# A change to a kernel

A Trainium2 kernel in raw Bass. Each change is traced through the code before it is run; then its result is given, and at the end why.

## The inputs

From the reference program:

~~~python
D_MODEL = 2048
BATCH = 1
SEQ = 256
DEPTH = 2
PLE_DIM = 256
POOL_EXPAND = 2
E_POOL = POOL_EXPAND * D_MODEL
POOL_WINDOWS = (2, 4, 8, 16)
N_POOL_GROUPS = len(POOL_WINDOWS)
G_POOL = E_POOL // N_POOL_GROUPS
N_HEADS = D_MODEL // 128
Q_RANK = 512
KV_RANK = 512
NOPE_DIM = 128
ROPE_DIM = 64
V_DIM = 128
QK_DIM = NOPE_DIM + ROPE_DIM
E_MLA = N_HEADS * V_DIM
ROPE_THETA = 10000.0
Q_BLOCK = 128
SM_SCALE = QK_DIM ** -0.5
NEG_INF = -1e30
EPS = 1e-6
N_POOL_LAYERS = (DEPTH + 1) // 2
N_MLA_LAYERS = DEPTH // 2
MLA_IN_DIM = Q_RANK + KV_RANK + ROPE_DIM + E_MLA
DEPTH_2 = 1
MEM_LEN = 256
HEAD_DIM = 64
A_WIDTH = 3 * D_MODEL // 8
A_HEADS = A_WIDTH // HEAD_DIM
A_PATTERNS = ((128, 1), (512, 4), (2048, 16))
B_WIDTH = D_MODEL // 4
B_HEADS = B_WIDTH // HEAD_DIM
BLOCK_Q = 128
C_HEADS = 4
C_VW = 3 * D_MODEL // 8
C_DV = C_VW // C_HEADS
C_DK = C_DV // 2
C_KW = C_HEADS * C_DK
C_GATE_RANK = 16
C_GATE_TAU = 16.0
C_CHUNK = 64
MIX_WIDTH = A_WIDTH + B_WIDTH + C_VW
def setup_inputs(seed=0):
    out = dict(first_inputs(seed))
    for name, value in second_inputs(seed + 1).items():
        if name != "x":
            out[name + "_2"] = value
    return out
def setup_inputs(seed=0):
    import zlib
    import numpy as np
    out = dict(_drawn_inputs(seed))
    spreads = {}
    factors = {'pool_scale': 2.949,
     'mla_q_norm': 4.87,
     'mla_kv_norm': 3.716,
     'ple_norm': 8.0,
     'mem_norm_2': 8.0,
     'f_bias_2': 64.0,
     'c_gate_b_2': 7.554,
     'c_norm_2': 5.779,
     'norm_cross_2': 8.0,
     'conv_b_2': 38.233,
     'norm_ffn_2': 8.0}
    for name, (base, spread) in spreads.items():
        noise = np.random.default_rng([zlib.crc32(name.encode()), seed]).standard_normal(out[name].shape)
        drawn = base * np.exp(spread * noise) if base else spread * noise
        out[name] = __import__('jax').numpy.asarray(drawn.astype(out[name].dtype))
    for name, factor in factors.items():
        out[name] = (out[name] * factor).astype(out[name].dtype)
    return out
~~~

## The kernel

This version passes the check below. Parts that the changes do not touch are left out, as marked.

~~~python
import math
from collections import namedtuple
from contextlib import ExitStack, contextmanager
import numpy as np
import concourse.bass as bass
from concourse import mybir
F32, F32R, I32 = mybir.dt.float32, mybir.dt.float32r, mybir.dt.int32
ACT = mybir.ActivationFunctionType
ALU = mybir.AluOpType
AXX = mybir.AxisListType.X
D = 2048
T = 256
# ... lines 13 to 17 left out
HEADS = 16
Q_RANK = KV_RANK = 512
NOPE, ROPE, VD = 128, 64, 128
A_W, B_W, C_KW, C_VW = 768, 512, 384, 768
A_H, B_H, C_H, C_DK, C_DV = 12, 8, 4, 96, 192
Z_W = 3 * A_W + 3 * B_W + B_H + 2 * C_KW + 2 * C_VW + 16
# ... lines 24 to 26 left out
Z_QC = Z_FL + B_H
# ... lines 28 to 35 left out
MIN_W = (Q_RANK + KV_RANK + ROPE + D) // 7
# ... lines 37 to 41 left out
LINEARS = [("pool", 160, 24), ("pool_out", 64, 4), ("proj0", 4, 4), ("gate0", 32, 4), ("mla_in", 56, 7), ("uq", 12, 6),
           ("ukv", 16, 8), ("mla_out", 32, 4), ("proj1", 4, 4), ("gate1", 32, 4), ("ckv", 16, 2), ("z", 104, 13),
# ... lines 44 to 54 left out
def shape_constants():
# ... lines 56 to 90 left out
    freq = (10000.0 ** (-np.arange(0, ROPE, 2, dtype=np.float32) / np.float32(ROPE))).astype(np.float32)
    return {"ident": ident, "flip": np.ascontiguousarray(ident[::-1]), "band": band.reshape(128, 4 * 384), "causal": causal, "rel": rel, "decay": decay,
            "masks": masks, "trio": trio, "freq": freq[None, :],
            "ones": np.ones((1, B_H * T), np.float32)}
Attention = namedtuple("Attention", "name heads d dv keys0")
class Tally:
    def __init__(self):
        self.n, self.reg, self.per = {}, None, {}
    def at(self, name, k=0):
        v = self.n.get(name, 0) + k
        return self.reg * self.per[name] + v if self.reg is not None and self.per.get(name) else v
# ... lines 102 to 104 left out
    def loop(self, reg, turns, **per):
        begin = dict(self.n)
        self.reg, self.per = reg, per
# ... lines 108 to 112 left out
        self.reg, self.per = None, {}
# ... lines 114 to 118 left out
def build(nc, a, out):
# ... lines 120 to 122 left out
    def S(name):
        if name not in sems:
            sems[name] = ctx.enter_context(nc.semaphore(name))
        return sems[name]
    base = (nc.sbuf_base + 63) // 64 * 64
    limit = nc.sbuf_usable_end
    def at(name, off, shape, dt=F32):
        size = int(np.prod(shape[1:])) * 4
        assert base + off + size <= limit, (name, base + off + size - limit)
        return nc.alloc_sbuf_tensor_at(name, shape, dt, offset=base + off)[:]
# ... lines 133 to 145 left out
    sums = fixed("square_sums", [128, 16, 2, 4])
    ms = fixed("mean_square", [128, 16, 2])
    rt = fixed("root", [128, 16, 2])
    rstd = fixed("rstd", [128, 16, 2])
    rc_cos = fixed("rope_cos", [128, 2, 32])
    rc_sin = fixed("rope_sin", [128, 2, 32])
    A0 = pos[0]
    def arena(name, off, shape, dt=F32):
        return at(name, A0 + off, shape, dt)
    xh = arena("x_hi", 0, [128, KT, T], F32R)
    xl = arena("x_lo", 16384, [128, KT, T], F32R)
    rows = arena("gain_rows", 32768, [128, 4, 128])
    hsq = arena("x_squares", 71680, [128, 2, D])
    y32 = arena("pool_y", 32768, [128, 32, T])
    band = arena("band", 65536, [128, 4, 384])
    ut = arena("u_tokens", 71680, [128, 2, 1024])
    sg = arena("silu_gate", 79872, [128, 2, 1024])
    plh = arena("pooled_hi", 88064, [128, 8, T], F32R)
    pll = arena("pooled_lo", 96256, [128, 8, T], F32R)
    mxs = arena("mixed_gated", 104448, [128, 2, 2, 512])
    yh = arena("pool_y_hi", 0, [128, 32, T], F32R)
    yl = arena("pool_y_lo", 32768, [128, 32, T], F32R)
    outt = arena("mixer_out", 65536, [128, 2, D])
    proj = arena("ple_proj", 81920, [128, 2, D])
    pgain = arena("post_gain", 98304, [128, D])
    sig = arena("ple_gate", 106496, [128, 2, 2, 512])
    ptok = arena("ple_tokens", 116736, [128, 2, 256])
    ph = arena("ple_hi", 118784, [128, 2, T], F32R)
# ... lines 174 to 180 stand in the diff
    qlh = arena("q_lat_hi", 83456, [128, 4, T], F32R)
    qll = arena("q_lat_lo", 87552, [128, 4, T], F32R)
    klh = arena("kv_lat_hi", 8192, [128, 4, T], F32R)
    kll = arena("kv_lat_lo", 12288, [128, 4, T], F32R)
    krope = [arena(f"k_rope{n}", 91648 + 256 * n, [128, 2, 32]) for n in range(4)]
    ra = arena("rope_a", 16384, [128, 2, HEADS, 32])
    rb = arena("rope_b", 20480, [128, 2, HEADS, 32])
    rc_ = arena("rope_c", 24576, [128, 2, HEADS, 32])
    rd = arena("rope_d", 28672, [128, 2, HEADS, 32])
    posi = arena("positions", 112640, [128, 2], I32)
    posf = arena("positions_f", 112672, [128, 2])
    freqs = arena("rope_freq", 112704, [128, 32])
    ang = arena("angle", 112896, [128, 2, 32])
    turns_ = arena("angle_turns", 113152, [128, 2, 32])
    red = arena("angle_reduced", 113408, [128, 2, 32])
    MLA_STAGE = [32768, 35328, 37888, 118784]
# ... lines 197 to 204 stand in the diff
    psm = arena("prob_sum", 30752, [128, 4, 2])
    prc = arena("prob_scale", 30784, [128, 4, 2])
    KVM = 115456 - 512
    memt = arena("mem_tokens", 32768, [128, 2, D])
    kvm = arena("mem_kv", KVM, [128, 2, 1024])
    relb = arena("rel_bias", 32768, [128, A_H, T])
    Z0 = 32768 + A_H * T * 4
    z = arena("z", Z0, [128, 2, Z_W])
    MIX0 = Z0 + 2 * Z_W * 4
    mix = arena("mixed", MIX0, [128, 2, D])
    hyb_stage = [MIX0 + 4 * (A_W + B_W) + 1024 * j for j in range(3)] + [MIX0 + 4 * D + 4 * (A_W + B_W)]
    SQ["a"] = SQ["b"] = [arena(f"hybrid_q_staged{j}", hyb_stage[j], [128, 2, 64]) for j in range(4)]
    SK["a"] = SK["b"] = [arena(f"hybrid_k_staged{j}", hyb_stage[j] + 512, [128, 2, 64]) for j in range(4)]
    lgd = arena("log_decay", 110784, [128, 2, 392])
    la = arena("gate_abs", MIX0, [128, 2, 392])
    lm = arena("gate_min", MIX0 + 3136, [128, 2, 392])
    glt = arena("gl_T", MIX0 + 6272, [17, T])
    w2a = arena("gate_w2", MIX0 + 7296, [17, C_KW])
    trio = arena("running_sum", MIX0 + 8832, [128, 256])
    relone = arena("rel_onehot", MIX0 + 9856, [33, 384])
    relrow = arena("rel_rows", MIX0 + 11392, [A_H, 384])
    flip = arena("flip", MIX0 + 12928, [128, 128])
    reltab = arena("rel_table", MIX0 + 13440, [33, A_H])
# ... lines 228 to 235 stand in the diff
    assert 4096 + 9 * 512 <= 3 * A_W * 4 and 4096 + C_DV * 4 <= 3 * A_W * 4
    gq = arena("gla_q_T", 0, [96, C_H, T])
    gk = arena("gla_k_T", 4096, [96, C_H, T])
    ge = [arena(f"gla_decay{n}", o, [96, C_H, T]) for n, o in enumerate((8192, 26624))]
    gqs = [arena(f"gla_q_decayed{n}", o, [96, C_H, T]) for n, o in enumerate((12288, 32768))]
    gks = [arena(f"gla_k_decayed{n}", o, [96, C_H, T]) for n, o in enumerate((16384, 36864))]
    gat = arena("gla_attn", 20480, [128, 3, C_H, 128])
    oc = arena("gla_out", 40960, [128, 2, C_H, C_DV])
    osq = arena("gla_squares", 32768, [128, 2, C_H, C_DV])
    cst = arena("gla_stats", 47104, [128, 3, 8])
    cqt = arena("cross_q", 32768, [128, 2, 512])
    cot = arena("cross_out", 36864, [128, 2, 512])
    fy = arena("ffn_y", 32768, [128, FKT, T])
    fgs = arena("ffn_gate", 109568, [128, 2, 512])
    fvs = arena("ffn_val", 113664, [128, 2, 512])
    fcv = arena("ffn_conv", 117760, [128, 4, T])
    fyl = arena("ffn_y_lo", 32768, [128, FKT, T], F32R)
    fyh = arena("ffn_y_hi", 76800, [128, FKT, T], F32R)
    fgain = arena("final_gain", 0, [128, D])
    fout = arena("final_out", 8192, [128, 2, D])
    ps = ctx.enter_context(nc.psum_tensor("ps", [128, 8, 512], F32))[:]
    def MM(s, tt):
        return ps[:, 2 * s + tt, :]
    def TB(b):
        return ps[:, 4 + b, :]
    rel_scratch = nc.dram_tensor("rel_scratch", (A_H, 384), F32, kind="Internal").ap()
    def weights(ap):
        return ap.rearrange("(k p) n -> p k n", p=128)
# ... lines 264 to 278 left out
    def products(eng, linear, more=0):
        eng.wait_ge(S("w_used"), UNITS_END[linear] + RING + more)
# ... lines 281 to 295 left out
    AT = {"mla": 0, "a": 16, "b": 28, "cross": 36, "end": 40}
    def heads_done(eng, before):
        eng.wait_ge(S("at_done"), AT[before] + 4)
# ... lines 299 to 309 left out
    MLA = Attention("mla", HEADS, NOPE, VD, 128)
    DILATED = Attention("a", A_H, 64, 64, 128)
    FORGETTING = Attention("b", B_H, 64, 64, 128)
    CROSS = Attention("cross", 4, 128, 128, 256)
    def over_heads(eng, t, parts, step, behind=0, **per_turn):
        before = None
# ... lines 316 to 331 left out
    def _(sp):
        t = Tally()
        def unit(src, kts, width):
            slot = t.n.get("unit", 0) % RAW
            sp.wait_ge(S("w_lo"), t.at("unit", 1))
            if t.reg is not None:
                sp.sem_inc(S("units_begun"), 1)
            n = len(kts) * width
            dst = raw[:, slot, 0:n].rearrange("p (k n) -> p k n", n=width)
            sp.dma_start(dst, src).then_inc(S(f"raw_full{slot}"), 16)
            t.add("unit")
        def chunk(w, nkt, col, width=512):
            for kts in units_of(nkt, width):
                unit(w[:, kts[0]:kts[-1] + 1, bass.ds(col, width)], kts, width)
        def load(dst, src, sem):
            sp.dma_start(dst, src).then_inc(S(sem), 16)
# ... lines 348 to 352 left out
        with sp.Fori(0, WB) as g, t.loop(g, WB, unit=UNITS_POOL):
# ... lines 354 to 356 left out
            for c in range(2):
                for kts in units_of(8):
                    unit(w_group[:, bass.ds(g, 1), kts[0]:kts[-1] + 1, c * 512:(c + 1) * 512].rearrange("p g k n -> p (g k) n"),
# ... lines 360 to 391 left out
        def forget_rows(dst, heads, ones_row, sums, sem):
            n = heads.stop - heads.start
            load(dst[ones_row:ones_row + 1].rearrange("o h t -> o (h t)"), a["c_ones"][:, 0:n * T], sem)
            load(dst[1 - ones_row:2 - ones_row].rearrange("o h t -> o (h t)"), sums[heads, :], sem)
        sp.wait_ge(S("at_L"), AT["a"] + 8)
        forget_rows(cq2, slice(0, 8), 0, crow, "forget_q")
        sp.wait_ge(S("at_stage"), AT["b"])
        forget_rows(ck2[:, 4:8, :], slice(0, 4), 1, ncrow, "forget_k0")
        sp.wait_ge(S("at_L"), AT["b"])
        forget_rows(ck2[:, 0:4, :], slice(4, 8), 1, ncrow, "forget_k1")
# ... lines 402 to 414 left out
        for n in range(4):
            tt, cols = n // 2, slice(n % 2 * 1024, n % 2 * 1024 + 1024)
# ... lines 417 to 420 left out
    def _(pe):
# ... lines 422 to 448 left out
        def chunk(xhi, xlo, nkt, width=512, ready=None):
# ... lines 450 to 452 left out
            for kts in units:
                slot = t.n.get("unit", 0) % RING
                pe.wait_ge(S("w_lo"), t.at("unit", RAW + 1))
                for n, k in enumerate(kts):
# ... lines 457 to 460 left out
                    for tt in range(2):
                        tok = slice(tt * 128, tt * 128 + 128)
                        dst = MM(s, tt)[:, 0:width]
                        pe.matmul(dst, xhi[:, k, tok], wh, start=k == 0, stop=False)
                        pe.matmul(dst, xhi[:, k, tok], wl, start=False, stop=False)
                        last = pe.matmul(dst, xlo[:, k, tok], wh, start=False, stop=k == nkt - 1)
# ... lines 467 to 511 left out
        with pe.Fori(0, WB) as g, t.loop(g, WB, unit=UNITS_POOL, chunk=6, set0=3, set1=3, bank=8, bank0=2, bank1=2,
# ... lines 513 to 519 left out
            for k2 in range(4):
                b = take_bank()
                for k in range(2):
                    f = (2 * k2 + k) * 128
                    pe.matmul(TB(b)[:, k * 256:k * 256 + 256], ut[:, 0, f:f + 128],
                              band[:, bass.ds(g, 1), 0:256].rearrange("p o n -> p (o n)"), start=True, stop=False)
                    last = pe.matmul(TB(b)[:, k * 256 + 128:k * 256 + 256], ut[:, 1, f:f + 128],
                                     band[:, bass.ds(g, 1), 256:384].rearrange("p o n -> p (o n)"), start=False, stop=True)
# ... lines 528 to 551 left out
        pe.wait_ge(S("k_roped"), 1)
        b = take_bank()
        for tt in range(2):
            last = pe.transpose(TB(b)[0:64, tt * 128:tt * 128 + 128], kpe[:, tt, :], ident)
        last.then_inc(S("t_full"), 1)
        xpose(lat[:, :, 0:512], 4)
        ready_q = last_banks(2)
        for _ in range(2):
            chunk(xh, xl, KT, MIN_W)
        for c in range(6):
            chunk(qlh, qll, 4, ready=ready_q if c == 0 else None)
            if c == 0:
                xpose(lat[:, :, 512:1024], 4)
                ready_kv = last_banks(2)
        with pe.Fori(0, 2) as g, t.loop(g, 2, unit=8, chunk=4, set0=2, set1=2):
            for c in range(4):
                chunk(klh, kll, 4, ready=ready_kv if c == 0 else None)
        V = {"mla": lambda kb, hd: kv[:, kb, bass.ds(hd * 256 + 128, 128)],
             "a": lambda kb, hd: z[:, kb, bass.ds(hd * 64 + Z_VA, 64)],
             "b": lambda kb, hd: z[:, kb, bass.ds(hd * 64 + Z_VB, 64)],
             "cross": lambda kb, hd: kvm[:, kb, bass.ds(hd * 128 + 512, 128)]}
        def keep_warm(n):
            for _ in range(n):
                pe.matmul(ps[:, 3, 0:256], ident, causal, start=True, stop=True)
        def attention(parts, chunks):
            def scores(j, head):
                s, (at, hd) = slot(j, 1), head(1)
                if t.reg is None and t.n.get("at", 0) == AT[parts[0].name] and j == 1:
                    evacuated(pe, chunks)
# ... lines 581 to 598 stand in the diff
            def output(j, head):
                s, (at, hd) = slot(j, 3), head(3)
                pe.wait_ge(S("at_PTE"), t.at("at", 4 + j - 2))
                n = 0
                for q, nb in enumerate((at.keys0 // 128, 2)):
                    for kb in range(nb):
                        last = pe.matmul(ps[:, s, q * at.dv:q * at.dv + at.dv], PTS[s][:, n, :], V[at.name](kb, hd),
                                         start=kb == 0, stop=kb == nb - 1)
                        n += 1
                last.then_inc(S("at_O"), 1)
            def step(j, head):
                if head(3):
                    s, (at, hd) = slot(j, 3), head(3)
                    pe.wait_ge(S("at_P"), t.at("at", j - 2))
                    for n in range((at.keys0 + 256) // 128):
                        last = pe.transpose(TB(s)[:, n * 128:n * 128 + 128], LG_[s][:, n * 128:n * 128 + 128], ident)
                    last.then_inc(S("at_PT"), 1)
                if head(0):
                    s, (at, hd) = slot(j, 0), head(0)
                    B, A = TB(s), ps[:, s, :]
                    if at is CROSS:
                        q_st, k_st = cqt[:, :, hd * 128:hd * 128 + 128], kvm[:, :, hd * 128:hd * 128 + 128]
                    else:
                        q_st, k_st = SQ[at.name][s], SK[at.name][s]
                        pe.wait_ge(S("at_stage"), t.at("at", 1 + j))
                    pe.wait_ge(S("at_PTE"), t.at("at", 1 + j))
                    if at is MLA:
                        pe.wait_ge(S("at_done"), t.at("at", 1 + j))
                    pe.sem_inc(S("heads_begun"), 1)
                    for tt in range(2):
                        pe.transpose(B[0:at.d, tt * 128:tt * 128 + 128], q_st[:, tt, 0:at.d], ident)
                        if at is MLA:
                            pe.transpose(A[0:ROPE, tt * 128:tt * 128 + 128], q_st[:, tt, NOPE:NOPE + ROPE], ident)
                        last = pe.transpose(B[0:at.d, 256 + tt * 128:384 + tt * 128], k_st[:, tt, 0:at.d], ident)
                    last.then_inc(S("at_T"), 1)
                if head(3) and parts == [MLA]:
                    output(j, head)
                if head(1):
                    scores(j, head)
                if head(3) and parts != [MLA]:
                    output(j, head)
# ... lines 640 to 642 left out
        evacuated(pe, "ukv")
        attention([MLA], "ukv")
# ... lines 645 to 677 left out
        pe.matmul(TB(b)[0:B_H, 0:256], lf8[:, 0, :], trio, start=True, stop=False)
        pe.matmul(TB(b)[0:B_H, 128:256], lf8[:, 1, :], trio[:, 0:128], start=False, stop=True).then_inc(S("t_full"), 1)
# ... lines 680 to 683 left out
        attention([DILATED, FORGETTING], "z")
        for hd in range(C_H):
# ... lines 686 to 691 left out
        def decay_sums(lv):
# ... lines 693 to 695 left out
            for hd in range(C_H):
                for tt in range(2):
                    o = ps[0:C_DK, 2 * s + hd // 2, (hd % 2) * 256 + tt * 128:(hd % 2) * 256 + tt * 128 + 128]
# ... lines 699 to 703 left out
        for tt in range(2):
            b = take_bank()
            tok = slice(tt * 128, tt * 128 + 128)
            for hd in range(C_H):
                last = pe.matmul(TB(b)[:, hd * 128:hd * 128 + 128], gk[:, hd, tok], gq[:, hd, tok], start=True, stop=True)
            last.then_inc(S("t_full"), 1)
        for lv in range(8):
# ... lines 711 to 713 left out
            for tt in range(2 if lv else 1):
                b = take_bank()
                ktok = slice(tt * 128, tt * 128 + 128)
                qtok = ktok if lv else slice(128, 256)
# ... lines 718 to 722 left out
        for hd in range(C_H):
            v0, v1 = (z[:, tt, Z_VC + hd * C_DV:Z_VC + (hd + 1) * C_DV] for tt in range(2))
            pe.matmul(ps[:, hd, 0:C_DV], gat[:, 0, hd, :], v0, start=True, stop=True)
            pe.matmul(ps[:, hd, C_DV:2 * C_DV], gat[:, 2, hd, :], v0, start=True, stop=False)
            last = pe.matmul(ps[:, hd, C_DV:2 * C_DV], gat[:, 1, hd, :], v1, start=False, stop=True)
# ... lines 728 to 732 left out
        attention([CROSS], "cq")
# ... lines 734 to 767 left out
    def _(act):
        t = Tally()
        def hi(k):
            for _ in range(k):
                u = t.n.get("unit", 0)
                if t.reg is not None or u < TOTAL_UNITS:
                    slot = u % RAW
                    full = 16 * (u // RAW + 1)
                    act.wait_ge(S(f"raw_full{slot}"), t.reg * (t.per["unit"] * 16 // RAW) + full if t.reg is not None else full)
                    act.wait_ge(S("w_used"), t.at("unit", 1))
                    act.activation(w_hi[:, u % RING, :], raw[:, slot, :], ACT.Copy).then_inc(S("w_hi"), 1)
# ... lines 779 to 788 left out
        def xpose_hi(dst, nkt, g0=None):
            for g in range(nkt // 2):
                act.wait_ge(S("t_full"), t.at("bank", 1))
                bank = TB(t.n["bank"] % 4)
                if g0 is None:
                    last = act.activation(dst[:, 2 * g:2 * g + 2, :].rearrange("p k n -> p (k n)"), bank, ACT.Copy)
                else:
                    for k in range(2):
                        last = act.activation(dst[:, 2 * g + k, :], bank[:, k * 256:k * 256 + 256], ACT.Copy,
# ... lines 798 to 800 left out
        def square(src, dst, scale=1.0, width=512):
            if t.n.get("junk"):
                act.wait_ge(S("junk_written"), t.at("junk"))
            act.activation(junk[:, 0:width], src, ACT.Square, scale=scale, accum_out=dst).then_inc(S("junk_written"), 1)
            t.add("junk")
        def first_chunk(g0=None, src=None, slot=None, between=None):
            for g in range(KT // 2):
                xpose_hi(xh[:, 2 * g:2 * g + 2, :], 2, None if g0 is None else g0 + 2 * g)
# ... lines 809 to 811 left out
                if src is not None:
                    c, tt = g // 2, g % 2
                    square(src[:, tt, c * 512:(c + 1) * 512], sums[:, slot, tt, c:c + 1])
            if src is not None:
# ... lines 816 to 821 left out
            if src is not None:
# ... lines 823 to 827 left out
        def read_out(s, dst, func=ACT.Copy, scale=None, width=512):
            for tt in range(2):
                last = act.activation(dst(tt), MM(s, tt)[:, 0:width], func, scale=1.0 if scale is None else rstd[:, scale, tt:tt + 1])
            last.then_inc(S(f"mm_free{s}"), 1)
        def from_bank(dst, src, *more):
            b = t.n["bank"] % 4
            act.wait_ge(S("t_full"), t.at("bank", 1))
            last = act.activation(dst, TB(b)[src], ACT.Copy)
            if more:
                last = act.activation(more[0], TB(b)[src], ACT.Copy, scale=more[1])
            last.then_inc(S(f"t_free{b}"), 1)
            t.add("bank")
        def gain_columns(tiles):
            b = t.n.get("bank", 0) % 4
            act.wait_ge(S("t_full"), t.at("bank", 1))
            for n in tiles:
                r = sum(x for _, x in GAIN_TILES[n])
                last = act.activation(gain[:, n * 128:n * 128 + r], TB(b)[:, n * 128:n * 128 + r], ACT.Copy)
# ... lines 846 to 856 left out
        with act.Fori(0, WB) as g, t.loop(g, WB, unit=UNITS_POOL, chunk=6, bank=8):
# ... lines 858 to 865 left out
            for c in range(2):
                for k2 in range(2):
                    b = t.n["bank"] % 4
                    act.wait_ge(S("t_full"), t.at("bank", 1))
                    for k in range(2):
                        f = c * 4 + 2 * k2 + k
                        last = act.activation(y32[:, bass.ds(g * 8 + f, 1), :].rearrange("p o n -> p (o n)"),
                                              TB(b)[:, k * 256:k * 256 + 256], ACT.Copy,
                                              scale=gain[:, bass.ds(g * 8 + (GAIN["pool_scale"] + f), 1)])
# ... lines 875 to 877 left out
        products(act, "pool")
        for n in range(6):
            k = slice(Y_PIECES[n], Y_PIECES[n + 1])
            act.activation(yh[:, k, :], y32[:, k, :], ACT.Copy).then_inc(S("y_hi"), 1)
# ... lines 882 to 898 left out
            if c == 0:
                act.wait_ge(S("rope_reduced"), 2)
                act.activation(rc_sin, ang, ACT.Sin)
                act.activation(rc_cos, red, ACT.Sin).then_inc(S("rope_tables"), 1)
        layer_end(0, 1)
        s = first_chunk(GAIN["pre1"], h, 3)
        def latent(s, tt, c0, c1, col, slot, part):
            square(MM(s, tt)[:, c0:c1], sums[:, slot, tt, part:part + 1], rstd[:, 3, tt:tt + 1], c1 - c0)
            return act.activation(lat[:, tt, col:col + c1 - c0], MM(s, tt)[:, c0:c1], ACT.Copy, scale=rstd[:, 3, tt:tt + 1])
        for tt in range(2):
            last = latent(s, tt, 0, MIN_W, 0, 4, 0)
        last.then_inc(S(f"mm_free{s}"), 1)
        s = chunk(8)
        more = Q_RANK - MIN_W
        for tt in range(2):
            latent(s, tt, 0, more, MIN_W, 4, 1)
            last = latent(s, tt, more, MIN_W, Q_RANK, 5, 0)
        last.then_inc(S(f"mm_free{s}"), 1)
        s = chunk(8)
        more = Q_RANK + KV_RANK - 2 * MIN_W
        for tt in range(2):
            latent(s, tt, 0, more, 2 * MIN_W, 5, 1)
            act.activation(kpe[:, tt, :], MM(s, tt)[:, more:more + ROPE], ACT.Copy, scale=rstd[:, 3, tt:tt + 1])
            last = act.activation(gm[:, tt, 0:MIN_W - more - ROPE], MM(s, tt)[:, more + ROPE:MIN_W], ACT.Silu, scale=rstd[:, 3, tt:tt + 1])
        last.then_inc(S(f"mm_free{s}"), 1)
        for c in range(4):
            if c == 1:
                root(4)
# ... lines 927 to 933 stand in the diff
        act.wait_ge(S("rstd4"), 1)
        act.wait_ge(S("rstd5"), 1)
        for c in range(6):
            read_out(chunk(2), lambda tt: qt[:, tt, c * 512:(c + 1) * 512], scale=4)
            if c == 0:
                xpose_hi(klh, 4, GAIN["kv_norm"])
        with act.Fori(0, 2) as g, t.loop(g, 2, unit=8, chunk=4):
            for c in range(4):
                read_out(chunk(2), lambda tt: kv[:, tt, bass.ds(g * 2048 + c * 512, 512)], scale=5)
        def attention(parts):
            def step(j, head):
                if head(3):
                    s, (at, hd) = slot(j, 3), head(3)
                    act.wait_ge(S("at_PT"), t.at("at", j - 2))
                    act.activation(PTS[s].rearrange("p k n -> p (k n)")[:, 0:at.keys0 + 256], TB(s)[:, 0:at.keys0 + 256], ACT.Copy)\
                       .then_inc(S("at_PTE"), 1)
                if head(0):
# ... lines 951 to 957 stand in the diff
                    act.wait_ge(S("at_L"), t.at("at", j - 1))
                    for q, (c0, n) in enumerate(((0, at.keys0), (at.keys0, 256))):
                        last = act.activation(LG_[s][:, c0:c0 + n], LG_[s][:, c0:c0 + n], ACT.Exp, bias=nmx[:, s, q:q + 1],
                                              accum_out=psm[:, s, q:q + 1])
                    last.then_inc(S("at_P"), 1)
            over_heads(act, t, parts, step, behind=3)
        attention([MLA])
        heads_done(act, "a")
        xpose_hi(ph, 2)
        for c in range(NCH):
            mixer_chunk(chunk(8) if c else first_chunk(), 6, c)
        layer_end(1, 6)
        for c in range(2):
            read_out(chunk(8) if c else first_chunk(GAIN["mem"], memt, 8), lambda tt: kvm[:, tt, c * 512:(c + 1) * 512], scale=8)
        from_bank(relrow, (slice(0, A_H), slice(0, 384)))
        banks_read(act, t)
        act.dma_start(rel_scratch, relrow).then_inc(S("rel_out"), 16)
        def z_out(s, col, width):
            read_out(s, lambda tt: z[:, tt, bass.ds(col, width)], scale=9, width=width)
        z_out(first_chunk(GAIN["mix"], h, 9), *Z_FIRST[0])
        z_out(chunk(8), *Z_FIRST[1])
        for n in range(A_H // 2):
            from_bank(relb[:, 2 * n:2 * n + 2, :].rearrange("p h n -> p (h n)"), (slice(0, 128), slice(0, 512)))
            if n % 2:
                hi(1)
        z_out(chunk(5), *Z_FIRST[2])
        act.wait_ge(S("ones_set"), 2)
        from_bank(glt[0:16, :], (slice(0, 16), slice(0, 256)))
# ... lines 986 to 993 left out
        from_bank(crow, (slice(0, B_H), slice(0, 256)), ncrow, -1.0)
# ... lines 995 to 1000 left out
        attention([DILATED, FORGETTING])
        heads_done(act, "cross")
        for hd in range(C_H):
            act.wait_ge(S("t_full"), t.at("bank", 1))
            b = t.n["bank"] % 4
            act.activation(gq[:, hd, :], TB(b)[0:C_DK, 0:256], ACT.Copy, scale=C_DK ** -0.5)
            act.activation(gk[:, hd, :], TB(b)[0:C_DK, 256:512], ACT.Copy).then_inc(S(f"t_free{b}"), 1)
            t.add("bank")
        for lv in range(8):
# ... lines 1010 to 1013 left out
            act.activation(ge[s], ps[0:C_DK, 2 * s:2 * s + 2, :].rearrange("p b (h n) -> p (b h) n", h=2), ACT.Exp, scale=1.0 / 16.0)\
# ... lines 1015 to 1031 left out
        products(act, "out2")
        read_out(first_chunk(GAIN["cross"], h, 10), lambda tt: cqt[:, tt, :], scale=10)
        attention([CROSS])
# ... lines 1035 to 1038 left out
        products(act, "co")
# ... lines 1040 to 1056 left out
        def y_hi(n):
            k = slice(8 * n, min(8 * n + 8, FKT))
            act.wait_ge(S("y_pairs"), 2 * n + 2 if n < 4 else 11)
            act.activation(fyh[:, k, :], fy[:, k, :], ACT.Copy).then_inc(S("fy_hi"), 1)
# ... lines 1061 to 1082 left out
    def _(dve):
# ... lines 1084 to 1094 left out
        def lo(k):
            for _ in range(k):
                u = t.n.get("unit", 0)
                if t.reg is not None or u < TOTAL_UNITS:
# ... lines 1099 to 1111 left out
        def xpose_lo(dst, hi_part, nkt, g0=None):
            for g in range(nkt // 2):
                dve.wait_ge(S("x_hi"), t.at("xh", 1))
                b = t.n["bank"] % 4
                if g0 is None:
                    k = slice(2 * g, 2 * g + 2)
                    last = dve.tensor_tensor(dst[:, k, :].rearrange("p k n -> p (k n)"), TB(b),
                                             hi_part[:, k, :].rearrange("p k n -> p (k n)").bitcast(F32), ALU.subtract)
                else:
                    for k in range(2):
                        c = g0 + 2 * g + k
                        last = dve.scalar_tensor_tensor(dst[:, 2 * g + k, :], TB(b)[:, k * 256:k * 256 + 256], gain[:, c:c + 1],
# ... lines 1124 to 1127 left out
        def first_chunk(g0=None, slot=None, between=None):
            for g in range(KT // 2):
                k = slice(2 * g, 2 * g + 2)
                xpose_lo(xl[:, k, :], xh[:, k, :], 2, None if g0 is None else g0 + 2 * g)
# ... lines 1132 to 1134 left out
            if slot is not None:
# ... lines 1136 to 1182 left out
        with dve.Fori(0, WB) as g, t.loop(g, WB, unit=UNITS_POOL, chunk=6, bank=8, xh=4):
# ... lines 1184 to 1187 left out
            for c in range(2):
                s = chunk(4)
                if c == 0:
                    for k in range(2):
                        dve.wait_ge(S(f"mm_free{k}"), t.reg * 3 + (t.n["chunk"] - 1) // 2 + 1)
# ... lines 1193 to 1196 left out
        for n in range(6):
            k = slice(Y_PIECES[n], Y_PIECES[n + 1])
# ... lines 1199 to 1206 left out
        def layer_end(n, slot, mixer):
# ... lines 1208 to 1210 left out
            def update(c):
                cols = slice(c * 512, c * 512 + 512)
# ... lines 1213 to 1292 left out
        def attention(parts):
            def logits(j, head):
                s, (at, hd) = slot(j, 1), head(1)
                dve.wait_ge(S("at_S"), t.at("at", j))
                scale = (NOPE + ROPE if at is MLA else at.d) ** -0.5
                for q, (c0, nk) in enumerate(((0, at.keys0), (at.keys0, 256))):
                    src, dst = ps[:, s, c0:c0 + nk], LG_[s][:, c0:c0 + nk]
                    if at is CROSS:
                        last = dve.tensor_scalar(dst, src, scale, None, ALU.mult)
                    else:
                        mask = relb[:, bass.ds(hd, 1), :].rearrange("p o n -> p (o n)") if at is DILATED else causal
                        last = dve.scalar_tensor_tensor(dst, src, scale, mask[:, 256 - nk:256], ALU.mult, ALU.add)
                link(last)
                for q, (c0, nk) in enumerate(((0, at.keys0), (at.keys0, 256))):
                    last = dve.reduce_max(nmx[:, s, q:q + 1], LG_[s][:, c0:c0 + nk], AXX, negate=True)
                last.then_inc(S("at_L"), 1)
            def output(j, head):
                s, (at, hd) = slot(j, 3), head(3)
                dve.wait_ge(S("at_O"), t.at("at", j - 2))
                link(dve.reciprocal(prc[:, s, :], psm[:, s, :]))
                for q in range(2):
                    src, scale = ps[:, s, q * at.dv:q * at.dv + at.dv], prc[:, s, q:q + 1]
                    if at is MLA:
                        gate = gm[:, q, bass.ds(hd * VD, VD)]
                        last = dve.scalar_tensor_tensor(gate, src, scale, gate, ALU.mult, ALU.mult)
                    else:
                        dst, col = {"a": (mix, 0), "b": (mix, A_W), "cross": (cot, 0)}[at.name]
                        last = dve.tensor_scalar(dst[:, q, bass.ds(hd * at.dv + col, at.dv)], src, scale, None, ALU.mult)
                last.then_inc(S("at_done"), 1)
            def step(j, head):
                if head(3) and parts == [MLA]:
                    output(j, head)
                if head(1):
                    logits(j, head)
                if head(3) and parts != [MLA]:
# ... lines 1328 to 1333 stand in the diff
        for c in range(1, NCH):
            skip(8)
        layer_end(1, 6, "mla_out")
        first_chunk(GAIN["mem"], 8, last_gated)
        skip(8)
        t.add("bank")
        first_chunk(GAIN["mix"], 9)
        skip(8)
        t.add("bank", A_H // 2)
        skip(8)
        t.add("bank")
        skip(8)
        gate_columns_out(dve)
        link(dve.tensor_tensor(la[:, :, C_KW:C_KW + B_H], z[:, :, Z_FL:Z_FL + B_H], fbias.unsqueeze(1).broadcast_to([128, 2, B_H]), ALU.add))
        for tt in range(2):
            dve.wait_ge(S("t_full"), t.at("bank", 1))
            b = t.n["bank"] % 4
            dve.tensor_copy(la[:, tt, 0:C_KW], TB(b)[:, 0:C_KW]).then_inc(S(f"t_free{b}"), 1)
            t.add("bank")
        banks_read(dve, t)
        link(dve.tensor_scalar(lm, la, 0.0, None, ALU.min))
        dve.scalar_tensor_tensor(la, la, 0.0, lm, ALU.max, ALU.subtract).then_inc(S("gate_abs"), 1)
        lo(3)
        dve.wait_ge(S("gate_exp"), 2)
        link(dve.tensor_tensor(lgd, lm, la, ALU.subtract))
        dve.tensor_scalar(lf8, lgd[:, :, C_KW:C_KW + B_H], 8.0, None, ALU.mult).then_inc(S("log_forget"), 1)
        skip(5)
        t.add("bank")
        skip(8)
        columns(2)
        for _ in Z_LAST:
            skip(8)
# ... lines 1366 to 1371 stand in the diff
        def attn_part(tt, lv, first=False):
            dve.wait_ge(S("t_full"), t.at("bank", 1))
            b = t.n["bank"] % 4
            src = TB(b).rearrange("p (h n) -> p h n", h=C_H)
            if first:
                ins = dve.tensor_tensor(gat[:, tt], src, gmask[:, 0, :].unsqueeze(1).broadcast_to([128, C_H, 128]), ALU.mult)
            elif lv == 0:
                ins = dve.tensor_copy(gat[:, 2], src)
            else:
                ins = dve.copy_predicated(gat[:, tt], gmask[:, lv, :].bitcast(I32).unsqueeze(1).broadcast_to([128, C_H, 128]), src)
            ins.then_inc(S(f"t_free{b}"), 1)
            t.add("bank")
        for tt in range(2):
            attn_part(tt, 0, True)
        banks_read(dve, t)
        def decayed(lv):
            dve.wait_ge(S("gla_e"), lv + 1)
            dve.tensor_tensor(gqs[lv % 2], gq, ge[lv % 2], ALU.mult)
            dve.tensor_tensor(gks[lv % 2], gk, ge[lv % 2], ALU.mult).then_inc(S("gla_s"), 1)
        decayed(0)
        for lv in range(8):
            if lv < 7:
                decayed(lv + 1)
            banks_read(dve, t)
            for tt in range(2 if lv else 1):
                attn_part(tt, lv)
        dve.wait_ge(S("gla_o"), 1)
        for tt in range(2):
            last = dve.tensor_copy(oc[:, tt], ps[:, 0:4, tt * C_DV:(tt + 1) * C_DV])
# ... lines 1401 to 1419 left out
        def add_chunk(s, col):
            for tt in range(2):
                hc = h[:, tt, bass.ds(col, 512)]
# ... lines 1423 to 1430 left out
        attention([CROSS])
# ... lines 1432 to 1435 left out
        def up_turn(width, tile, then, units=8):
# ... lines 1437 to 1444 left out
            col = lambda name, k: gain[:, bass.ds(tile + (GAIN[name] + k), 1)]
# ... lines 1446 to 1450 left out
            for k in range(nt):
                last = dve.scalar_tensor_tensor(fcv[:, k, 1:T], bank(k)[:, 0:T - 1], col("conv_w1", k), fcv[:, k, 1:T], ALU.mult, ALU.add)
            link(last)
            lo(min(then, 1))
            for k in range(nt):
                last = dve.scalar_tensor_tensor(fcv[:, k, 2:T], bank(k)[:, 0:T - 2], col("conv_w0", k), fcv[:, k, 2:T], ALU.mult, ALU.add)
# ... lines 1457 to 1467 left out
            for k2 in range(2):
                n = min(2, nt - 2 * k2)
                b = t.n["bank"] % 4
                ins = dve.tensor_tensor(fy[:, bass.ds(tile + 2 * k2, n), :], fcv[:, 2 * k2:2 * k2 + n, :],
# ... lines 1472 to 1479 left out
        def y_lo(n):
            k = slice(8 * n, min(8 * n + 8, FKT))
            dve.wait_ge(S("fy_hi"), n + 1)
            dve.tensor_tensor(fyl[:, k, :], fy[:, k, :], fyh[:, k, :].bitcast(F32), ALU.subtract).then_inc(S("fy_lo"), 1)
        for n in range(2):
            y_lo(n)
            lo(2)
        up_turn(512, 36, 8, units=4)
        for n in range(2, 4):
            y_lo(n)
            lo(2)
        lo(4)
        up_turn(384, 40, 3, units=0)
        for n in range(4, 6):
            y_lo(n)
        for c in range(NCH):
            add_chunk(chunk(len(units_of(FKT)) - (0 if c else 3)), c * 512)
        norm(12)
        dve.wait_ge(S("final_gained"), NCH)
        for tt in range(2):
            for c in range(2):
                cols = slice(c * 1024, c * 1024 + 1024)
                dve.tensor_scalar(fout[:, tt, cols], fout[:, tt, cols], rstd[:, 12, tt:tt + 1], None, ALU.mult).then_inc(S("final"), 1)
    @block.gpsimd
    def _(pool):
        t = Tally()
        Q = {"mla": lambda hd: qt[:, :, bass.ds(hd * 192, 192)], "a": lambda hd: z[:, :, bass.ds(hd * 64 + Z_QA, 64)],
             "b": lambda hd: z[:, :, bass.ds(hd * 64 + Z_QB, 64)]}
        K = {"mla": lambda hd: kv[:, :, bass.ds(hd * 256, 128)], "a": lambda hd: z[:, :, bass.ds(hd * 64 + Z_KA, 64)],
# ... lines 1509 to 1528 stand in the diff
        def load(dst, src, sem):
            pool.dma_start(dst, src).then_inc(S(sem), 16)
        def layer_end(n):
            products(pool, "pool" if n == 0 else "ukv", 8)
            load(pgain, a["post_norm"][n:n + 1, :].broadcast_to([128, D]), f"post_gain_in{n}")
            pool.wait_ge(S(f"post_gain_in{n}"), 16)
            for c in range(NCH):
                chunk_out(pool, ("pool_out", "mla_out")[n], c)
                cols = slice(c * 512, c * 512 + 512)
                for tt in range(2):
                    last = pool.tensor_tensor(outt[:, tt, cols], outt[:, tt, cols], pgain[:, cols], ALU.mult)
                last.then_inc(S("post_gained"), 1)
        load(posi, a["positions"].rearrange("o (t p) -> p (o t)", p=128), "pos_in")
        load(freqs, a["c_freq"].broadcast_to([128, 32]), "pos_in")
        load_gains(pool, (1, 2, 3), "rows_in1")
        load(causal, a["c_causal"], "causal_in")
        load(ptok, tokens(a["p"][0, 0]), "ple_in0")
        pool.wait_ge(S("h_in"), 32)
        for c in range(NCH):
            cols = slice(c * 512, c * 512 + 512)
            for tt in range(2):
                last = pool.tensor_tensor(hsq[:, tt, cols], h[:, tt, cols], h[:, tt, cols], ALU.mult)
            last.then_inc(S("x_squared"), 1)
        layer_end(0)
        products(pool, "proj0")
        load(ptok, tokens(a["p"][1, 0]), "ple_in1")
        def first_mla(j):
            if j == 0:
                pool.wait_ge(S("q_roped"), 2)
            chunk_out(pool, "ukv", j // 2, of=8)
        stage(MLA, first_mla)
# ... lines 1560 to 1570 left out
        load(fbias, a["f_bias_2"].broadcast_to([128, B_H]), "hyb_in")
        load(trio, a["c_trio"], "hyb_in")
        pool.wait_ge(S("rel_out"), 16)
        for hd in range(A_H):
            load(relb[:, hd, :], bass.AP(tensor=rel_scratch.tensor, offset=hd * 384, ap=[[1, 128], [1, 256]]), "rel_in")
        stage(DILATED, lambda j: chunk_out(pool, "z", 5, of=13))
        stage(FORGETTING)
# ... lines 1578 to 1587 left out
        products(pool, "up")
        load(fgain, a["norm_final_2"].unsqueeze(0).broadcast_to([128, D]), "final_gain_in")
        pool.wait_ge(S("final_gain_in"), 16)
        for c in range(NCH):
            chunk_out(pool, "down", c)
            cols = slice(c * 512, c * 512 + 512)
# ... lines 1594 to 1602 left out
def kernel(**inputs):
# ... lines 1604 to 1611 left out
    out = nc.dram_tensor("out_0", (1, T, D), F32, kind="ExternalOutput").ap()
# ... lines 1613 to 1615 left out
~~~

## The check

Each version is built for the chip and then run in the instruction-level simulator with its race detector on. The run must end, and the outputs must be finite and agree with the reference within bounds. A version can fail by a data race, a semaphore race, a deadlock, NaN or inf, wrong values, a read of memory that it has not written, or a refusal by the build. The simulator fills memory that was never written with NaN and refuses most reads of bytes that still belong to an earlier tile. The race detector takes semaphore waits and drains, with what follows from them, as order. Queue order serves between TensorE's matmuls and transposes, except in the row-tile case below; on another engine it does not order a compute instruction's write after an earlier compute instruction's read, whatever the distance. It also counts as data races, when nothing orders them, two engines on one PSUM bank and 32-partition quadrant, reads included; two matmuls from different row tiles of one tiling mode into one bank and quadrant; and two Pool instructions in which different Q7 cores both read or both write the same 16 partitions, the cores being counted from each operand's start partition. A wait on an engine's compute instruction covers its earlier compute instructions. Most reads of SBUF or PSUM bytes last written under another tensor's name are refused, padding included.

## Change 1, to the kernel above

~~~diff
--- before.py
+++ after.py
@@ -174,7 +174,7 @@
     pl = arena("ple_lo", 120832, [128, 2, T], F32R)
     lat = arena("latents", 32768, [128, 2, 1024])
     kpe = arena("k_pe", 40960, [128, 2, 64])
-    kpt = arena("k_pe_T", 41472, [64, T])
+    kpt = arena("k_pe_T", 41472, [128, T])
     gm = arena("mla_gate", 42496, [128, 2, D])
     qt = arena("mla_q", 58880, [128, 2, HEADS * 192])
     kv = arena("mla_kv", 83456, [128, 2, HEADS * 256])
@@ -197,8 +197,8 @@
     SQ = {"mla": [arena(f"q_staged{j}", MLA_STAGE[j], [128, 2, 192]) for j in range(4)]}
     SK = {"mla": [arena(f"k_staged{j}", MLA_STAGE[j] + 1536, [128, 2, 128]) for j in range(4)]}
     QK = [arena(f"qk_T{j}", 7680 * j + 2560, [128, 2, T]) for j in range(4)]
-    PTS = [arena(f"p_T{j}", 7680 * j + 2560, [128, 4, 128]) for j in range(4)]
-    QP = [arena(f"q_pe_T{j}", 7680 * j + 4608, [64, T]) for j in range(4)]
+    PTS = [arena(f"p_T{j}", 7680 * j, [128, 4, 128]) for j in range(4)]
+    QP = [arena(f"q_pe_T{j}", 7680 * j + 4608, [128, T]) for j in range(4)]
     LG_ = [arena(f"logits{j}", 7680 * j + 5632, [128, 512]) for j in range(4)]
     assert 7680 * 4 <= 32768
     nmx = arena("neg_max", 30720, [128, 4, 2])
@@ -228,8 +228,8 @@
     fbias = arena("f_bias", MIX0 + 13504, [128, B_H])
     lf8 = arena("log_forget", MIX0 + 13536, [128, 2, B_H])
     crow, ncrow = junk[0:B_H, 0:256], junk[0:B_H, 256:512]
-    cq2 = arena("forget_q", 32768, [2, B_H, T])
-    ck2 = arena("forget_k", 40960, [2, B_H, T])
+    cq2 = arena("forget_q", 32768, [66, B_H, T])[64:66]
+    ck2 = arena("forget_k", 40960, [66, B_H, T])[64:66]
     dmat = arena("gla_sums", Z0 + 4096, [128, 9, 128])
     gmask = arena("gla_masks", Z0 + 4 * Z_W, [128, 8, 128])
     cnb = arena("c_norm", Z0 + 4 * Z_W + 4096, [128, C_DV])
@@ -581,18 +581,15 @@
                 pe.wait_ge(S("at_done"), t.at("at", j))
                 if at is FORGETTING:
                     pe.wait_ge(S("rows_staged"), t.at("at", j) - AT["b"])
-                    pe.wait_ge(S("forget_k0" if t.reg is None else "forget_k1"), 32)
+                if t.reg is None and j == 1 and at is not FORGETTING:
+                    if at is not CROSS:
+                        pe.wait_ge(S(f"{at.name}_padded"), 1)
                 pe.wait_ge(S("at_TE"), t.at("at", j))
                 for q, (c0, nk) in enumerate(((0, at.keys0), (at.keys0, 256))):
                     dst, tok = ps[:, s, c0:c0 + nk], slice(q * 128, q * 128 + 128)
-                    if at is FORGETTING:
-                        row = hd + 4 if isinstance(hd, int) and hd < 4 else hd - 4
-                        pe.matmul(dst, QP[s][0:2, tok], ck2[:, bass.ds(row, 1), 0:nk].rearrange("p o n -> p (o n)"),
-                                  start=True, stop=False)
                     if at is MLA:
-                        pe.matmul(dst, QP[s][0:ROPE, tok], kpt[:, 0:nk], start=True, stop=False)
-                    last = pe.matmul(dst, QK[s][0:at.d, 0, tok], QK[s][0:at.d, 1, 0:nk],
-                                     start=at is not FORGETTING and at is not MLA, stop=True)
+                        pe.matmul(dst, QP[s][:, tok], kpt[:, 0:nk], start=True, stop=False)
+                    last = pe.matmul(dst, QK[s][:, 0, tok], QK[s][:, 1, 0:nk], start=at is not MLA, stop=True)
                 last.then_inc(S("at_S"), 1)
                 if t.reg is None and t.n.get("at", 0) == AT[parts[0].name] and j < 3:
                     keep_warm(6)
@@ -927,7 +924,7 @@
                 root(5)
             if c == 2:
                 hi(2)
-                from_bank(kpt, (slice(0, 64), slice(0, 256)))
+                from_bank(kpt[0:64], (slice(0, 64), slice(0, 256)))
                 xpose_hi(qlh, 4, GAIN["q_norm"])
             col = c * MIN_W + MIN_W - more - ROPE
             read_out(chunk(6 if c == 2 else 8), lambda tt: gm[:, tt, col:col + MIN_W], ACT.Silu, scale=3, width=MIN_W)
@@ -951,7 +948,7 @@
                     s, (at, hd) = slot(j, 0), head(0)
                     act.wait_ge(S("at_T"), t.at("at", 1 + j))
                     if at is MLA:
-                        act.activation(QP[s], ps[0:ROPE, s, 0:256], ACT.Copy)
+                        act.activation(QP[s][0:ROPE], ps[0:ROPE, s, 0:256], ACT.Copy)
                     act.activation(QK[s][0:at.d], TB(s)[0:at.d, :].rearrange("p (m n) -> p m n", m=2), ACT.Copy).then_inc(S("at_TE"), 1)
                 if head(2):
                     s, (at, hd) = slot(j, 2), head(2)
@@ -1328,6 +1325,11 @@
                     output(j, head)
             over_heads(dve, t, parts, step, behind=3, chain=8)
         dve.wait_ge(S("causal_in"), 16)
+        products(dve, "ukv")
+        dve.memset(kpt[64:128], 0.0)
+        for n in range(4):
+            last = dve.memset(QP[n][64:128], 0.0)
+        last.then_inc(S("mla_padded"), 1)
         attention([MLA])
         xpose_lo(pl, ph, 2)
         first_chunk()
@@ -1366,6 +1368,9 @@
         evacuated(dve, "z")
         products(dve, "z")
         banks_read(dve, t)
+        for n in range(4):
+            last = dve.memset(QK[n][64:128].rearrange("p m n -> p (m n)"), 0.0)
+        last.then_inc(S("a_padded"), 1)
         attention([DILATED, FORGETTING])
         t.add("bank", C_H)
         dve.wait_ge(S("gla_in"), 48)
@@ -1509,20 +1514,30 @@
              "b": lambda hd: z[:, :, bass.ds(hd * 64 + Z_KB, 64)]}
         def stage(part, first=None):
             def rows_of(s, hd):
-                pool.tensor_copy(QP[s][0:2, :], cq2[:, bass.ds(hd, 1), :].rearrange("p o n -> p (o n)")).then_inc(S("rows_staged"), 1)
+                row = hd + 4 if isinstance(hd, int) and hd < 4 else hd - 4
+                pool.tensor_copy(QK[s][64:66, 0, :], cq2[:, bass.ds(hd, 1), :].rearrange("p o n -> p (o n)"))
+                pool.tensor_copy(QK[s][64:66, 1, :], ck2[:, bass.ds(row, 1), :].rearrange("p o n -> p (o n)")).then_inc(S("rows_staged"), 1)
             def step(j, head):
                 s, (at, hd) = slot(j, 0), head(0)
                 if first and not head(4):
                     first(j)
                 if head(4) or t.n.get("at"):
                     pool.wait_ge(S("at_T"), t.at("at", j - 3))
+                if at is FORGETTING and head(4):
+                    pool.wait_ge(S("rows_staged"), t.at("at", j) - AT["b"])
                 pool.tensor_copy(SQ[at.name][s], Q[at.name](hd))
                 pool.tensor_copy(SK[at.name][s], K[at.name](hd)).then_inc(S("at_stage"), 1)
                 if at is FORGETTING and head(4):
+                    if t.reg is not None and j == 0:
+                        pool.wait_ge(S("forget_k1"), 32)
                     pool.wait_ge(S("at_S"), t.at("at", j - 3))
+                    pool.wait_ge(S("at_stage"), t.at("at", j + 1))
                     rows_of(s, hd)
                 elif at is FORGETTING and j == 3:
                     pool.wait_ge(S("forget_q"), 32)
+                    pool.wait_ge(S("forget_k0"), 32)
+                    pool.wait_ge(S("at_S"), AT["b"])
+                    pool.wait_ge(S("at_stage"), t.at("at", j + 1))
                     for n in range(4):
                         rows_of(n, n)
             over_heads(pool, t, [part], step)
~~~

### Trace

1. The hunks in order.
- `kpt` grows from 64 to 128 partitions, same offset 41472.
- `PTS[j]` moves from 7680j+2560 (aliasing `QK[j]`) to 7680j; `QP[j]` grows to 128 partitions.
- `cq2`, `ck2` move from partitions 0:2 to 64:66, same offsets.
- PE `scores`: the `forget_k0/1` wait and the forgetting matmul go; a `{name}_padded` wait comes; operands span 128 partitions.
- ACT writes `kpt[0:64]` and `QP[s][0:ROPE]`.
- DVE zeroes `kpt[64:128]`, `QP[n][64:128]` after `products(dve, "ukv")`, increments `mla_padded`.
- DVE zeroes `QK[n][64:128]`, increments `a_padded`.
- Pool `rows_of` writes `QK[s][64:66]` from `cq2` and `ck2`; new waits on `rows_staged`, `forget_k0/1`, `at_S`, `at_stage`.

2. Layout per slot: `PTS` 0..2048, `QK` 2560..4608, `QP` 4608..5632, `LG_` 5632..7680. These are disjoint, and `at` sizes by `shape[1:]`, so no byte total changes. `PTS[0]` covers 0..2048 (`xh`), `PTS[1]` 7680..9728 (`klh` begins at 8192), `PTS[2]` 15360..17408 (`kll`, `ra`), `PTS[3]` 23040..25088 (`rb`, `rc_`). Can the first `PTS` write hit live data? It waits `at_PT`, raised by a PE transpose queued behind the ukv matmuls, which complete in order per the Trainium skill, "TensorE: Matmul & The Clock Gate". That transpose also follows `at_stage`, which follows `q_roped` >= 2. Those buffers are finished by then. `output` reads n = 0..2 (or 0..3 for cross), exactly the `keys0 + 256` columns ACT copied.

3. MLA padding. `kpt[64:128]` occupies 41472..42496, between `kpe` and `gm`; ACT writes only partitions 0:64. `QP[1]` is 12288..13312, the bytes of `kll`, read by the ukv matmuls; `products(dve, "ukv")` waits on `w_used` at `UNITS_END["ukv"] + RING`, which closes that write after read. `QP[2]` (19968..20992) and `QP[3]` (27648..28672) overlap `ra`, `rb`, `rc_`. The rope arithmetic lies in lines left out. PE waits `mla_padded` >= 1 at the first `scores` (j == 1, unrolled), and one increment on the last memset covers the earlier ones. Zero rows times zero rows leave the rope product unchanged. `QK` has d = 128, fully written by ACT.

4. Can the new DVE wait on `w_used` stall? The last ukv units need the DVE `lo` passes and ACT's `read_out`. The wait sits directly before `attention([MLA])`, whose first `at_S` needs PE past `evacuated(pe, "ukv")`. A weight-feeding step inside DVE's attention would be required for a cycle, and the printed `step` has none.

5. Dilated padding. The memsets on `QK[n][64:128]` follow `evacuated(dve, "z")` and `products(dve, "z")`, so `xh`/`xl` reads of the z product are over. ACT writes `QK[s][0:64]` under the same name, so PE reads 128 written partitions. PE waits `a_padded` at j == 1 with `at` DILATED. With `parts` = [DILATED, FORGETTING] the heads run on as one sequence, so forgetting needs no separate wait. Rows 66:128 stay zero: the `PTS` move is what keeps ACT's probability copy from overwriting them.

6. Forgetting product. `forget_rows(cq2, ..., 0, crow)` puts ones in row 0, sums in row 1; `ck2` has ones_row 1, so `ncrow` in row 0 and ones in row 1. On partitions 64 and 65 the contraction adds 1·ncrow[k] + crow[q]·1, the term the removed matmul gave, before the same scale. Row index: hd 0..3 as ints give 4..7 (`forget_k0`); hd 4..7 give 0..3 (`forget_k1`). The DMA destinations keep their byte ranges and the SP waits, on other partitions of the same `relb` bytes.

7. Pool stage for forgetting, `AT["b"]` = 28. First turn, heads 28..31: at j == 3, waits `forget_q` 32, `forget_k0` 32, `at_S` >= 28, `at_stage` >= 28+4 = 32. `at_S` >= 28 means scores of dilated heads up to 27 are done, so no dilated head reads nonzero rows 64:66. Does it stall? Staging 31 needs `at_T` >= 28. Scores(27) needs `at_TE` 28 and `at_done`, neither tied to `rows_staged`. PE transposes of head 28 need `at_stage` 29, already raised. `forget_k0` needs `at_stage` >= 28 on SP, already raised. No cycle forms. Four `rows_of` calls take `rows_staged` to 4; scores(28) at step 29 waits 29 − 28 = 1.

8. Second turn, heads 32..35. Whether `over_heads` runs it under a register is in lines left out; the passing PE line chose `forget_k1` when `t.reg is not None`. The condition `head(4)` must hold for head 32 although 36 lies beyond the part, so `head(4)` looks four heads back, matching `first and not head(4)`. At j = 0: `at_T` >= 29, `rows_staged` >= 32 − 28 = 4 (met), stage, `forget_k1` 32 (SP needs `at_L` >= 28, from scores(27)), `at_S` >= 29, so scores(28) has read slot 0 before the overwrite. `at_stage` >= 33 is Pool's own count. At j = 3 (head 35): `rows_staged` >= 7 after heads 32..34, `at_S` >= 32, `at_stage` >= 36, rising to 8; scores(35) waits 36 − 28 = 8. Every count is reachable. If the turn is a register loop, `t.at("at", j) - AT["b"]` is the expression PE already builds.

9. Does `at_S` >= 32 stall with `at_stage`? Scores(31) runs in PE step 32 after the transposes of head 32, needing `at_stage` 33, raised before. Scores(28) runs in step 29, needing only `at_stage` 30. The order is satisfied at each j.

10. Pool cores. The copies start at partition 64 with two partitions; counted from the start partition, core 0 handles them, while the 128-partition staging copies use core 4 there. Do two such instructions overlap unordered? Staging to `rows_of` is closed by the `at_stage` >= j+1 wait on the last staging copy. `rows_of` to the next staging is closed by `rows_staged` in the second turn. In the first turn staging precedes the rows. Consecutive `rows_of` copies use the same core. After head 35 the next Pool work is in lines left out. Partition starts of 64 are quadrant aligned for Pool and DVE.

11. Names. `QK[s][64:66]` are written under `qk_T`, read by PE under `qk_T`. `cq2`, `ck2` partitions 64:66 are written by DMA under their own names before Pool reads. ACT's `QK[s][0:64]` write and Pool's write touch different partitions. For cross, ACT writes all 128 partitions, so no padding is needed; its overwrite follows `at_T` long after.

12. Row tiles. Every score matmul now has K = 128, so no two row tiles meet in a bank, the hazard in the Trainium skill, "PSUM — Partial Sum Buffer". `start` is true on each group's first matmul.

13. No fault is found in the printed lines. The riskiest new access is Pool's write to `QK[s][64:66]`, closed by `at_S` >= 28 and `at_S` >= j−3 against PE and by the `at_stage` and `rows_staged` waits against other cores. The remaining risk is a race in unseen lines. The forecast is a pass.

Verdict before the run: it passes the check (chance of passing: 73 in 100).

### Result

The version passed the check. It also gave the right result on a Trainium2 chip.

## Why change 1 passed

A near version failed with a data race:

~~~text
RaceCondition: Serialization hazard (Pool instruction with Q7 core 4 reading SBUF partitions 64-79 then Pool instruction with Q7 core 0 reading SBUF partitions 64-79): the earlier instruction is Pool instruction #129 and engine Pool is only synchronized with Pool instructions through #123 when the current instruction issues; two Q7 cores both reading, or both writing, the same 16 SBUF partitions at the same time can corrupt data and hang the Pool engine (seen on trn2 hardware). Make the Pool engine wait for the earlier instruction's completion before it issues the current one.
Earlier instruction:
[cut]
~~~

From that version to this one:

~~~diff
--- before.py
+++ after.py
@@ -1524,4 +1524,6 @@
                 if head(4) or t.n.get("at"):
                     pool.wait_ge(S("at_T"), t.at("at", j - 3))
+                if at is FORGETTING and head(4):
+                    pool.wait_ge(S("rows_staged"), t.at("at", j) - AT["b"])
                 pool.tensor_copy(SQ[at.name][s], Q[at.name](hd))
                 pool.tensor_copy(SK[at.name][s], K[at.name](hd)).then_inc(S("at_stage"), 1)
@@ -1530,4 +1532,5 @@
                         pool.wait_ge(S("forget_k1"), 32)
                     pool.wait_ge(S("at_S"), t.at("at", j - 3))
+                    pool.wait_ge(S("at_stage"), t.at("at", j + 1))
                     rows_of(s, hd)
                 elif at is FORGETTING and j == 3:
@@ -1535,4 +1538,5 @@
                     pool.wait_ge(S("forget_k0"), 32)
                     pool.wait_ge(S("at_S"), AT["b"])
+                    pool.wait_ge(S("at_stage"), t.at("at", j + 1))
                     for n in range(4):
                         rows_of(n, n)
~~~

The weakest place was Pool's `rows_of`. Its operands `cq2`, `ck2` and `QK[s][64:66]` start at partition 64, so Q7 core 0 serves them. The 128-partition staging copies `SQ`/`SK` reach partitions 64-79 through core 4.

The deciding rule comes from the message: two Q7 cores must not both read, or both write, the same 16 partitions unordered, whatever the bytes. The Trainium skill, "GPSIMD Engine Reference", states that consecutive Pool instructions are no barrier between cores.

`pool.wait_ge(S("at_stage"), t.at("at", j + 1))` closes it. In the `j == 3` branch it waits for 32, the `SK` copy of head 31, before the first `rows_of`. The near version lacked it, and its message shows core 4 reading, then core 0. The pair is likely that `SK` copy and the first `cq2` copy. `at_S` >= 28 implies only `at_stage` >= 29, which is head 28. That leaves heads 29 to 31 uncovered, six copies, which matches the six instructions #124 to #129 that follow #123.

The same wait under `head(4)` closes the second turn. The `rows_staged` wait closes the reverse order, core 0 then core 4. No run of a version lacking only one of these two is shown.

The trace in hindsight. Step 10 decided it, naming cores 0 and 4 and both closing waits.

Step 6 is false in "the same `relb` bytes": `relb` ends at 45056, so `ck2[:, 4:8, :]` (45056..49152) lies in `z`; the kept `at_stage` >= 28 wait precedes that load.

Step 9 is false in "needing only `at_stage` 30": scores(28) also waits `at_done` >= 29, `at_TE` >= 29 and `rows_staged` >= 1.

Steps 3 (rope buffers under `QP[2]`, `QP[3]`), 4 (`w_used`), 8 (`over_heads`) and 10 (Pool work after head 35) rested on left-out lines. The pass settles them for the check: no race, no stall.

To carry over. When a change moves a Pool compute operand to a new start partition, count its Q7 core from that start and compare it with the neighbouring Pool instructions on the same 16 partitions. Where different cores both read or both write there, find a completion wait or an explicit drain in each direction.
